# A change to a kernel

A Trainium2 kernel in raw Bass. Each change is traced through the code before it is run; then its result is given, and at the end why.

## The inputs

From the reference program:

~~~python
D_MODEL = 1024
BATCH = 1
SEQ = 256
DEPTH = 2
N_META = 16
BLOCK = 128
SSD_HEADS = 8
SSD_HEAD_DIM = 64
SSD_D = SSD_HEADS * SSD_HEAD_DIM
SSD_GROUPS = 2
SSD_STATE = 64
SSD_CONV = 4
SSD_CONV_DIM = SSD_D + 2 * SSD_GROUPS * SSD_STATE
FOX_HEADS = 4
FOX_HEAD_DIM = 64
FOX_D = FOX_HEADS * FOX_HEAD_DIM
MLA_HEADS = 4
MLA_Q_LORA = 256
MLA_KV_LORA = 128
MLA_NOPE = 64
MLA_ROPE = 32
MLA_V = 64
MLA_D = MLA_HEADS * MLA_V
ROPE_THETA = 10000.0
D_MIX = SSD_D + FOX_D + MLA_D
IN_SIZES = [SSD_D, SSD_CONV_DIM, SSD_HEADS,
            FOX_D, FOX_D, FOX_D, FOX_HEADS,
            MLA_Q_LORA, MLA_KV_LORA, MLA_ROPE]
N_IN = sum(IN_SIZES)
IN_SPLITS = [int(s) for s in np.cumsum(IN_SIZES)[:-1]]
D_FF = 2816
ALPHA = (2 * DEPTH) ** 0.25
BETA = (8 * DEPTH) ** -0.25
EPS = 1e-5
POOL_WIDTH = D_MODEL // 4
FOURIER_WIDTH = D_MODEL // 4
ATTN_WIDTH = D_MODEL // 2
POOL_WINDOWS = (2, 4, 8, 16)
N_POOL_GROUPS = len(POOL_WINDOWS)
POOL_GROUP_DIM = POOL_WIDTH // N_POOL_GROUPS
def setup_inputs(seed=0):
    out = dict(first_inputs(seed))
    for name, value in second_inputs(seed + 1).items():
        if name != "x":
            out[name + "_2"] = value
    return out
def setup_inputs(seed=0):
    import zlib
    import numpy as np
    out = dict(_drawn_inputs(seed))
    spreads = {}
    factors = {'conv_b': 3.887,
     'd_skip': 8.0,
     'ssd_norm_g': 5.646,
     'mla_q_norm_g': 8.0,
     'mla_kv_norm_g': 8.0,
     'lam_k1_2': 5.152,
     'lam_k2_2': 8.0}
    for name, (base, spread) in spreads.items():
        noise = np.random.default_rng([zlib.crc32(name.encode()), seed]).standard_normal(out[name].shape)
        drawn = base * np.exp(spread * noise) if base else spread * noise
        out[name] = __import__('jax').numpy.asarray(drawn.astype(out[name].dtype))
    for name, factor in factors.items():
        out[name] = (out[name] * factor).astype(out[name].dtype)
    return out
~~~

## The kernel

This version passes the check below. Parts that the changes do not touch are left out, as marked.

~~~python
from collections import namedtuple
from contextlib import ExitStack
import numpy as np
import concourse.bass as bass
from concourse import mybir
F32 = mybir.dt.float32
F32R = mybir.dt.float32r
ALU = mybir.AluOpType
ACT = mybir.ActivationFunctionType
AX_X = mybir.AxisListType.X
P = 128
D = 1024
# ... lines 13 to 16 left out
T1 = SEQ + N_META
# ... lines 18 to 37 left out
MISC, CKV, CQ0, XBC0, Z0 = 0, 1, 2, 4, 15
FQ, FK, FV = (10, 13), (11, 14), (12, 19)
SSD_HEADS, FOX_HEADS, MLA_HEADS, HD, ROPE = 8, 4, 4, 64, 32
CONV = 4
# ... lines 42 to 48 stand in the diff
TILES = [(0, 128), (128, 128), (256, 16)]
TRI = [0, 272, 416]
TRI_W = [T1 - t for t, _ in TILES]
# ... lines 52 to 62 left out
P1 = {}
_n = 0
for _name, _w in (("ln1g", 8), ("ln1b", 8), ("ln2g", 8), ("ln2b", 8), ("ln3g", 8), ("ln3b", 8), ("convw", 24),
                  ("convb", 6), ("dskip", 4), ("ssdg", 4), ("qg", 2), ("kvg", 1), ("rowbias", 1), ("rowsign", 1),
                  ("alog", 1), ("firstg", 8), ("uq", 2 * 384), ("ukv", 512)):
    P1[_name] = _n
# ... lines 69 to 80 left out
ATT_SCALE = 64 ** -0.5
HALF = T2 // 2 + 1
CC = {}
# ... lines 84 to 90 stand in the diff
CC_W = _n
CC_FIRST = CC["band"]
AL_W = ATT_HEADS * 2 * 256
CONSTS_W = CC_W + AL_W
def shape_constants():
    c = np.zeros((P, CONSTS_W), np.float32)
    def put(name, a, rows=slice(0, P)):
        a = np.asarray(a, np.float64).astype(np.float32)
        c[rows, CC[name]:CC[name] + a.shape[1]] = a
    put("ident", np.eye(P))
    put("onesD", np.full((P, P), 1.0 / D))
    put("ones256", np.full((P, P), 1.0 / 256))
    put("ones128", np.full((P, P), 1.0 / 128))
    r32 = np.zeros((32, 32))
    for i in range(16):
# ... lines 106 to 125 stand in the diff
                                 for (t, _), kw in zip(QTILES, KEYS)], axis=1))
    put("eps1", np.full((P, 1), EPS1))
    put("eps2", np.full((P, 1), EPS2))
    put("one", np.ones((P, 1)))
    band = np.zeros((4, 256, 256))
    for g, w in enumerate(POOL_WINDOWS):
        for t in range(256):
            lo, hi = max(t - w // 2, 0), min(t + w - w // 2, 256)
            band[g, lo:hi, t] += 1.0 / (hi - lo)
            band[g, t, t] -= 1.0
    put("band", band.reshape(4, 2, P, 256).transpose(2, 0, 1, 3).reshape(P, -1))
# ... lines 137 to 139 left out
    put("cs", np.cos(ang) * once)
    put("ss", np.where(t[:, None] == P, 0.0, np.sin(ang)))
# ... lines 142 to 144 left out
    put("ccos", np.kron(np.eye(2), np.cos(ang) * ortho))
    put("csin", np.kron(np.eye(2), -np.sin(ang) * ortho))
# ... lines 147 to 149 left out
    c[:, CC_W:] = np.concatenate([(-sl / ATT_SCALE * absd).reshape(2, P, 256).transpose(1, 0, 2).reshape(P, -1)
# ... lines 151 to 154 left out
        self.sem, self.per_layer, self.start = sem, per_layer, start
    def at(self, layer, n):
        return layer * self.per_layer + (n + self.start)
def build(nc, hidden0, w_up, w_down, w_in1, w_out1, w_in2, w_out2, prm1, prm2, consts, out):
    with ExitStack() as ctx:
        def sb(name, shape, dt=F32):
            return ctx.enter_context(nc.sbuf_tensor(name, shape, dt))
        def sem(name):
            return ctx.enter_context(nc.semaphore(name))
        def signal(name, per_layer, start=0):
            return Signal(sem(name), per_layer, start)
        LINE = 16
        raw = sb("raw", [P, 2, 2 * W_WIDE])
        w_hi = sb("w_hi", [P, 2, 2 * W_WIDE], F32R)
        sb("gap", [P, 2 * LINE])
        w_lo = sb("w_lo", [P, 2, 2 * W_WIDE], F32R)
        sb("gap0", [P, LINE])
        x_hi_all = sb("x_hi", [P, KD * X_PITCH + 2 * LINE], F32R)
        sb("gap1", [P, 2 * LINE])
        x_lo_all = sb("x_lo", [P, KD * X_PITCH], F32R)
        sb("gap2", [P, LINE])
        rstd = sb("rstd", [P, T1])
        h = sb("h", [P, KD, T1])
        pj = sb("pj", [P, IN1, T1])
# ... lines 179 to 181 left out
        plain = nc.alloc_sbuf_tensor_at("plain", [P, PLAIN_W], F32R, offset=nc.sbuf_base - (IN1 * T1 - PLAIN_AT) * 4)
        silu = sb("silu", [P, 2, T1])
        prod = sb("prod", [P, 2, T1])
        prm = sb("prm", [P, PRM_W])
        cst = sb("cst", [P, CC_W])
        std = sb("std", [P, 2, T1])
        h_sum = sb("h_sum", [P, T1])
        sq_sum = sb("sq_sum", [P, T1])
        neg_mean = sb("neg_mean", [P, T1])
        kept = sb("kept", [P, 2 * KD])
        small = sb("small", [P, 96])
        HID_HI_W, HID_LO_W = NF * T1 + 4 * LINE, NF * T1 + LINE
        HID_HI_T2, HID_LO_T2 = 3 * LINE, LINE
        hid_hi_all = sb("hid_hi", [P, HID_HI_W], F32R)
        hid_lo_all = sb("hid_lo", [P, HID_LO_W], F32R)
# ... lines 197 to 202 stand in the diff
            n = int(np.prod(shape))
            a = scr[:, used[0]:used[0] + n]
            used[0] += n
            assert used[0] <= SCRATCH
            if len(shape) == 2:
                a = a.rearrange("p (a b) -> p a b", a=shape[0])
            if len(shape) == 3:
                a = a.rearrange("p (a b c) -> p a b c", a=shape[0], b=shape[1])
            return a
        def con(name, w=128, rows=slice(0, P)):
            return cst[rows, CC[name]:CC[name] + w]
        def par(table, name, k=0, w=1, rows=slice(0, P)):
            return prm[rows, table[name] + k:table[name] + k + w]
# ... lines 216 to 232 left out
        def offset(n, T):
# ... lines 234 to 317 left out
        proj_ready = signal("proj_ready", IN1)
        rows_u = signal("rows_u", 1)
        rows_ln = signal("rows_ln", 1)
        rows_ready = signal("rows_ready", 1)
        mla_sq = signal("mla_sq", 1)
        mla_sum = signal("mla_sum", 1)
# ... lines 324 to 329 stand in the diff
        ukv_done = signal("ukv_done", 1)
        qn_ready = signal("qn_ready", 1)
        kv_ready = signal("kv_ready", 1)
# ... lines 333 to 389 left out
        xc = take(6, T1)
        xtok = take(3, 512)
        tok_cum = take(3, 64)
        tok_dt = take(3, 64)
        vfox = take(3, 256)
        vmla = take(3, 256)
        cqn = take(3, T1)
        qn = take(2, T1)
        qr = take(T1)
        kn = take(2, T1)
        kr = take(T1)
        qraw = take(T1)
        row_u = take(T1)
        row_l = take(T1)
        row_sp = take(T1)
# ... lines 405 to 410 stand in the diff
        decays = cst[:, CC_FIRST:CC_FIRST + SSD_HEADS * S_W].rearrange("p (h w) -> p h w", h=SSD_HEADS)
        gmask = cst[:, CC_FIRST + SSD_HEADS * S_W:CC_FIRST + (SSD_HEADS + 2) * S_W].rearrange("p (g w) -> p g w", g=2)
        assert CC_FIRST + (SSD_HEADS + 2) * S_W <= CC_W
        used[0] = HID_HI_T2 + KD * T2
# ... lines 415 to 421 left out
        prob2 = take(2, 4, T2)
        attn = take(2, 2, T2)
        atok = take(2, T2)
        used[0] = HID_HI_W + HID_LO_T2 + KD * T2
        vtok = take(2, 512)
        attn_t = take(2, 2, T2)
        sqo = take(4, T2)
        poolm = take(2, T2)
# ... lines 430 to 435 left out
        ROWS = slice(ROW0, P)
        head_rows = lambda hh: slice(64 * (hh % 2), 64 * (hh % 2) + 64)
# ... lines 438 to 463 left out
        def _(sp):
# ... lines 465 to 506 left out
            for c, (k0, k1) in enumerate(OUT_PARTS):
                sp.wait_ge(out_ready, c + 1)
                sp.dma_start(out[:, k0:k1, :], pj[:, k0:k1, 0:T2]).then_inc(stored, 16)
            sp.wait_ge(stored, 16 * len(OUT_PARTS))
        @block.tensor
        def _(pe):
# ... lines 513 to 638 left out
            def level_variance(norm, T):
                pe.wait_ge(sq_summed, norm + 1)
                mm(ps[:, 7, 0:T], con("onesD"), sq_sum[:, 0:T], start=True, stop=True).then_inc(square_mean, 1)
            def mean(norm, T):
                pe.wait_ge(h_summed, norm + 1)
                mm(ps[:, 6, 0:T], con("onesD"), h_sum[:, 0:T], start=True, stop=True).then_inc(mean_ready, 1)
            def variance_of_parts(norm, T):
# ... lines 646 to 648 left out
                mm(ps[:, 7, 0:T], con("onesD"), squares[KD - 1][:, 0:T], start=False, stop=True).then_inc(square_mean, 1)
            def mean_of_parts(norm, T):
# ... lines 651 to 653 left out
                mm(ps[:, 6, 0:T], con("onesD"), h[:, KD - 1, T1 - T:T1], start=False, stop=True).then_inc(mean_ready, 1)
            def rms_mean_square(norm):
                pe.wait_ge(sq_summed, norm + 3 * DEPTH)
                mm(ps[:, 7, 0:T2], con("onesD"), sq_sum[:, 0:T2], start=True, stop=True).then_inc(var_ready, 1)
            def last_mean_square():
# ... lines 659 to 661 left out
                mm(ps[:, 7, 0:T2], con("onesD"), pj[:, 2 * KD - 1, 0:T2], start=False, stop=True).then_inc(var_ready, 1)
# ... lines 663 to 694 left out
            def mixer1(l, turn0, event):
# ... lines 696 to 705 left out
                def latent_sums():
                    pe.wait_ge(mla_sq.sem, mla_sq.at(l, 1))
                    mm(ps[:, 6, 0:T1], con("ones128"), lat_sq[:, 0, :], start=True, stop=True)
# ... lines 709 to 718 stand in the diff
                    for i, (t, n) in enumerate(TILES):
                        for r, src in enumerate((row_cum, row_sp)):
                            c = (2 * i + r) * 64
                            last = tr(ps[0:n, 7, c:c + 64], src[ROWS, t:t + n], ident[ROWS, ROWS])
# ... lines 723 to 744 left out
                def rotate_queries():
                    pe.wait_ge(kv_ready.sem, kv_ready.at(l, 1))
                    mm(ps[:, 5, m0:T1], con("rot"), qraw[:, m0:T1], start=True, stop=True).then_inc(qrot_done.sem, 1)
# ... lines 748 to 754 left out
                def ssd_g():
                    pe.wait_ge(tok_ready.sem, tok_ready.at(l, 2))
                    for i, (t, n) in enumerate(TILES):
                        for g in range(2):
                            rows = slice(64 * g, 64 * g + 64)
# ... lines 760 to 780 left out
                def ssd_sums():
                    pe.wait_ge(proj_scaled.sem, proj_scaled.at(l, 19))
                    pe.wait_ge(y_taken.sem, y_taken.at(l, 4))
                    for g in range(2):
                        pe.wait_ge(sqy_ready.sem, sqy_ready.at(l, g + 1))
                        for c in range(2):
                            last = mm(ps[:, YSS_BANK[g], 0:T1], con("ones256"), ssd_sq[g][:, c, :], start=c == 0, stop=c == 1)
                    last.then_inc(yss_ready.sem, 1)
                def fox_values(c):
                    pe.wait_ge(proj_ready.sem, proj_ready.at(l, FV[c] + 1))
# ... lines 791 to 794 left out
                    for i, (t, n) in enumerate(TILES):
                        last = tr(ps[0:n, V_BANK, P * i:P * i + P], pj[:, FV[c], t:t + n], ident)
                    last.then_inc(vf_t.sem, 1)
                def att_s(pair):
                    if pair == 0:
                        pe.wait_ge(kr_ready.sem, kr_ready.at(l, 1))
                        pe.wait_ge(qr_ready.sem, qr_ready.at(l, 1))
                    else:
                        pe.wait_ge(nm_ready.sem, nm_ready.at(l, 2 * pair))
# ... lines 804 to 809 stand in the diff
                        return ps[0:QTILES[i][1], PAIR_BANK + e, S_COL[i]:S_COL[i] + KEYS[i]]
                    for i in order:
                        (t, n), kw = QTILES[i], KEYS[i]
                        for e, n_ in enumerate(heads):
                            hr = head_rows(n_)
                            if fox:
                                q, k = pj[hr, FQ[half], t:t + n], pj[hr, FK[half], 0:kw]
                            else:
                                q, k = qn[hr, half, t:t + n], kn[hr, half, 0:kw]
                            mm(dst(i, e), q, k, start=i == 2, stop=False)
                    for i in order[::-1]:
                        (t, n), kw = QTILES[i], KEYS[i]
                        for e, n_ in enumerate(heads):
                            if not fox:
                                r0 = ROPE * (2 * half + e)
# ... lines 825 to 832 stand in the diff
                    pe.wait_ge(p_ready.sem, p_ready.at(l, pair + 1))
                    if pair == 0:
                        pe.wait_ge(g_masked.sem, g_masked.at(l, 1))
                    else:
                        pe.wait_ge(pt_ready.sem, pt_ready.at(l, pair))
                    ends = slice(64, P)
# ... lines 839 to 851 left out
                def att_o(pair):
# ... lines 853 to 859 left out
                    v, half = vfox if pair % 2 else vmla, pair // 2
                    heads = [(ps[64 * e:64 * e + 64, O_BANK[pair], :], ptr[:, e, :],
                              slice(HD * (2 * half + e), HD * (2 * half + e) + HD)) for e in range(2)]
# ... lines 863 to 920 left out
            def mixer2(l, turn0, event, norm):
# ... lines 922 to 925 left out
                def feature_sums():
# ... lines 927 to 931 left out
                    mm(ps[:, 6, 510:512], con("ccos"), pj[:, F0:F0 + 2, 0], start=True, stop=True).then_inc(pq_done.sem, 1)
# ... lines 933 to 1094 left out
        def _(act):
            fn = nc.scalar.activation
            def hi_unit(j, u, width, place=TIGHT):
                if width == W_NARROW:
                    fn(narrow_at(w_hi, place, j, u), narrow_raw(j, u), ACT.Copy).then_inc(hi_done, 1)
                else:
                    c = slice(u * width, (u + 1) * width)
                    fn(w_hi[:, j, c], raw[:, j, c], ACT.Copy).then_inc(hi_done, 1)
# ... lines 1103 to 1122 left out
            def first_cast(it, j, T):
# ... lines 1124 to 1126 left out
                fn(hid_of(T)[0][:, f, 0:T], src, ACT.Copy).then_inc(first_casts, 1)
# ... lines 1128 to 1159 left out
            def closing_gain(k):
                fn(pj[:, k, 0:T2], h[:, k, T1 - T2:T1], ACT.Identity, scale=par(P2, "nextg", k)).then_inc(gained, 1)
# ... lines 1162 to 1264 left out
            def level_up(q, turn0, level, T):
                def unit_hi(it, j, u, width, used):
                    act.wait_ge(raw_landed[j], (turn0 + it) * 16 + 16)
                    act.wait_ge(unit_used, used)
                    hi_unit(j, u, width, level_place(T))
                def pair(it, j, width):
# ... lines 1271 to 1275 left out
                    fn(silu[:, j, 0:T], silu[:, j, 0:T], ACT.Silu, bias=offset(2 * j, T)).then_inc(silu_done, 1)
# ... lines 1277 to 1281 left out
                    fn(hid_of(T)[0][:, f, 0:T], prod[:, j:j + 1, 0:T], ACT.Copy).then_inc(cast_done, 1)
# ... lines 1283 to 1306 left out
            def crossing_norm(norm, next_turn, T):
                act.wait_ge(mean_ready, norm + 1)
                fn(neg_mean[:, 0:T], ps[:, 6, 0:T], ACT.Copy, scale=-1.0).then_inc(mean_negated, 1)
# ... lines 1310 to 1353 left out
            def mixer1(l, turn0):
                def weights(unit):
                    hi_next(turn0 * 4 + unit, BESIDE_274 if unit < IN1 else TIGHT)
                def bias(i):
                    act.wait_ge(proj_scaled.sem, proj_scaled.at(l, i + 1))
                    kept_tokens = pj[:, i, first_token(l, i):T1]
                    fn(kept_tokens, kept_tokens, ACT.Identity, bias=wblk[:, i:i + 1]).then_inc(proj_ready.sem, 1)
                def rows():
                    act.wait_ge(rows_u.sem, rows_u.at(l, 1))
                    fn(row_l[ROWS, :], row_u[ROWS, :], ACT.Abs)
                    act.drain()
                    fn(row_l[ROWS, :], row_l[ROWS, :], ACT.Exp, scale=-1.0)
# ... lines 1366 to 1371 stand in the diff
                def latent_rstd():
                    act.wait_ge(mla_ss.sem, mla_ss.at(l, 1))
                    fn(std[:, :, :], ps[:, 5:7, 0:T1], ACT.Ln, bias=con("eps1", 1))
                    act.drain()
                    fn(std[:, :, :], std[:, :, :], ACT.Exp, scale=-0.5).then_inc(mla_rstd.sem, 1)
                def seed(c):
                    act.drain()
                    fn(xc[:, c, :], pj[:, XBC0 + c, :], ACT.Identity, bias=par(P1, "convb", c),
                       scale=par(P1, "convw", CONV * c + CONV - 1)).then_inc(conv_seed.sem, 1)
                def queries():
                    act.wait_ge(uq_done.sem, uq_done.at(l, 1))
                    m0 = first_token(l, FQ[0])
                    fn(qn[:, :, m0:T1], ps[:, 5:7, m0:T1], ACT.Copy)
                    fn(qraw[:, m0:T1], ps[:, 7, m0:T1], ACT.Copy).then_inc(qn_ready.sem, 1)
# ... lines 1386 to 1390 left out
                def gates():
                    for i in range(Z0, Z0 + 4):
                        act.wait_ge(proj_scaled.sem, proj_scaled.at(l, i + 1))
                        kept_tokens = pj[:, i, first_token(l, i):T1]
                        fn(kept_tokens, kept_tokens, ACT.Silu, bias=wblk[:, i:i + 1]).then_inc(proj_ready.sem, 1)
                    load_log_exp()
                def decay_pair(pair):
# ... lines 1398 to 1405 left out
                    both = decays[:, 2 * pair:2 * pair + 2, :]
                    fn(both, both, ACT.Exp, scale=-1.0).then_inc(decay.sem, 1)
# ... lines 1408 to 1414 left out
                def pt_copy(pair):
# ... lines 1416 to 1418 left out
                    fn(ptr[:, :, 0:PT_META], ps[:, T_BANK:T_BANK + 2, 0:PT_META], ACT.Copy)
                    c = slice(PT_META if Q_FIRST[l] == 0 else PT_END1, PT_W)
                    fn(ptr[0:N_META, :, c], ps[0:N_META, T_BANK:T_BANK + 2, c], ACT.Copy).then_inc(pt_ready.sem, 1)
                def o_high(pair):
# ... lines 1423 to 1428 left out
                    fn(cat1(T)[0][:, O_SLOT[pair], 0:T], src, ACT.Copy).then_inc(cat_hi.sem, 1)
# ... lines 1430 to 1432 left out
                def ssd_rstd():
                    act.wait_ge(yss_ready.sem, yss_ready.at(l, 1))
                    for g in range(2):
                        fn(std[:, g, :], ps[:, YSS_BANK[g], 0:T1], ACT.Ln, bias=con("eps1", 1))
# ... lines 1437 to 1442 left out
                            .then_inc(h_ready, 1)
                def ssd_high(c):
                    act.wait_ge(ssd_cat.sem, ssd_cat.at(l, c + 1))
# ... lines 1446 to 1451 stand in the diff
                rows()
                weights(6)
                bias(3)
# ... lines 1455 to 1525 left out
            def mixer2(l, turn0):
# ... lines 1527 to 1531 left out
                def halves(bank):
# ... lines 1533 to 1536 left out
                def f_tokens():
                    act.wait_ge(pq_done.sem, pq_done.at(l, 1))
                    fn(first_row, ps[:, 6, 510:512], ACT.Copy)
                    fn(pq, ps[:, 5, :].rearrange("p (e d) -> p e d", e=4), ACT.Copy).then_inc(pq_ready.sem, 1)
# ... lines 1541 to 1546 left out
                def fourier_high():
                    act.wait_ge(f3_done.sem, f3_done.at(l, 1))
                    fn(cat_hi2[:, 2:4, :], halves(6), ACT.Copy).then_inc(cat2_hi.sem, 2)
                def a_tokens():
                    act.wait_ge(a_t.sem, a_t.at(l, 1))
                    fn(atok, halves(7), ACT.Copy).then_inc(a_tok.sem, 1)
                def window_means():
                    act.wait_ge(pm_done.sem, pm_done.at(l, 1))
                    fn(poolm, halves(5), ACT.Copy).then_inc(pm_ready.sem, 1)
# ... lines 1556 to 1572 left out
                def at_copy(hh):
# ... lines 1574 to 1576 left out
                    fn(attn_t[:, hh % 2, :, :], halves(T2_BANK), ACT.Copy).then_inc(at2_ready.sem, 1)
# ... lines 1578 to 1588 left out
                def att_high(hh):
                    act.wait_ge(att_cat.sem, att_cat.at(l, hh + 1))
                    fn(cat_hi2[:, 4 + hh, :], pj[:, Q[hh], 0:T2], ACT.Copy).then_inc(cat2_hi.sem, 1)
# ... lines 1592 to 1637 left out
            def opening(landed, k0, k1, done, pieces):
                act.wait_ge(landed, 16)
                for u in range(2):
                    fn(first_part(w_hi, u, k0, k1), first_part(raw, u, k0, k1), ACT.Copy).then_inc(done, 1)
                for i in pieces:
                    act.wait_ge(h_in[i], 16)
                    for k in range(*H_PIECES[i]):
                        fn(x1_hi[:, k, 0:T1], h[:, k, :], ACT.Copy).then_inc(xh_first, 1)
# ... lines 1646 to 1651 left out
            for l in range(DEPTH):
                t0, q, r0 = l * TURNS1, l * 2, l * 3
                T = OUT_T[l]
                if l == 0:
                    up(q, t0 + SEC1["ffn1"], T1, place=OPENING)
                else:
# ... lines 1658 to 1663 stand in the diff
                before_level_out_proj(t0 + SEC1["out"], r0 + 1, "ln2g", "ln2b", T)
                level_norm(r0 + 1, t0 + SEC1["ffn2"], T)
                level_up(q + 1, t0 + SEC1["ffn2"], LEVEL_UP[q + 1], T)
# ... lines 1667 to 1692 left out
        def _(dve):
# ... lines 1694 to 1697 left out
            def lo_unit(turn, j, u, width, place=TIGHT):
# ... lines 1699 to 1704 left out
                v.tensor_tensor(dst, src, high.bitcast(F32), ALU.subtract).then_inc(lo_done, 1)
# ... lines 1706 to 1709 left out
            def up(q, turn0, T, *last_waits, crossing=False, place=TIGHT):
                ha, hb = hid_of(T)
                def take(it, j):
                    gate, upb, half = ps[:, 2 * j, :], ps[:, 2 * j + 1, :], prod[:, j, 0:T]
                    dve.wait_ge(unit_used, turn0 * 4 + it * 4 + (2 * j + 1 + START))
                    v.tensor_tensor(silu[:, j, 0:T], gate[:, 0:T], rstd[:, 0:T], ALU.mult).then_inc(gate_ready, 1)
                    dve.wait_ge(unit_used, turn0 * 4 + it * 4 + (2 * j + 2 + START))
                    v.scalar_tensor_tensor(out=half, in0=upb[:, 0:T], scalar=0.5, in1=rstd[:, 0:T],
                                           op0=ALU.mult, op1=ALU.mult).then_inc(up_free, 1)
# ... lines 1719 to 1730 left out
                def give(it, j):
                    half = prod[:, j, 0:T]
# ... lines 1733 to 1858 left out
            def level_up(q, turn0, level, T):
# ... lines 1860 to 1867 left out
                def pair(it, j, width):
                    gate, upb, half = ps[:, 2 * j, :], ps[:, 2 * j + 1, :], prod[:, j, 0:T]
# ... lines 1870 to 1991 left out
            def crossing_up(turn0, T):
# ... lines 1993 to 1999 left out
                def level(j):
                    gate, upb, half = ps[:, 2 * j, :], ps[:, 2 * j + 1, :], prod[:, j, 0:T]
# ... lines 2002 to 2009 left out
                def scale_level(j):
                    half = prod[:, j, 0:T]
                    dve.drain()
                    v.tensor_tensor(silu[:, j, 0:T], silu[:, j, 0:T], rstd[:, 0:T], ALU.mult)
                    last = v.scalar_tensor_tensor(out=half, in0=half, scalar=0.5, in1=rstd[:, 0:T], op0=ALU.mult, op1=ALU.mult)
                    if j == 1:
                        last.then_inc(pairs_levelled, 1)
                def finish(j):
                    half = prod[:, j, 0:T]
                    for dst, n in ((silu[:, j, 0:T], 2 * j), (half, 2 * j + 1)):
# ... lines 2020 to 2041 left out
            def mixer1(l, turn0):
                def row_arguments():
# ... lines 2044 to 2049 stand in the diff
                                           op0=ALU.max, op1=ALU.add)
                    dve.drain()
                    v.tensor_scalar(row_u[ROWS, :], row_sp[ROWS, :], acoef[ROWS, :], -1.0, ALU.mult, ALU.mult)
                    dve.drain()
                    v.tensor_tensor_scan(row_cum[ROWS, :], con("one", 1, ROWS).broadcast_to([P - ROW0, T1]),
                                         row_u[ROWS, :], 0.0, ALU.mult, ALU.add).then_inc(rows_ready.sem, 1)
                def latents():
                    dve.wait_ge(mla_rstd.sem, mla_rstd.at(l, 1))
                    for b in range(3):
                        src, gain = (CQ0 + b, par(P1, "qg", b)) if b < 2 else (CKV, par(P1, "kvg"))
                        last = v.scalar_tensor_tensor(out=cqn[:, b, :], in0=pj[:, src, :], scalar=gain,
                                                      in1=std[:, b // 2, :], op0=ALU.mult, op1=ALU.mult)
                    last.then_inc(cqn_ready.sem, 1)
                def rotate(dst, plain, bank, ready, m):
                    v.tensor_tensor(rot_t[:, 0, m:T1], plain[:, m:T1], con("cos", T1)[:, m:T1], ALU.mult)
                    v.tensor_tensor(rot_t[:, 1, m:T1], ps[:, bank, m:T1], con("sin", T1)[:, m:T1], ALU.mult)
                    dve.drain()
                    v.tensor_tensor(dst[:, m:T1], rot_t[:, 0, m:T1], rot_t[:, 1, m:T1], ALU.add).then_inc(ready.sem, 1)
                def rotary_key():
                    dve.wait_ge(kr_raw.sem, kr_raw.at(l, 1))
                    rotate(kr, ps[:, 3, 0:T1], 4, kr_ready, 0)
# ... lines 2071 to 2079 left out
                def convolution(c):
                    dve.wait_ge(conv_seed.sem, conv_seed.at(l, c + 1))
                    for d in range(1, CONV):
                        last = v.scalar_tensor_tensor(out=xc[:, c, d:T1], in0=pj[:, XBC0 + c, 0:T1 - d],
# ... lines 2084 to 2089 left out
                def token_rows():
                    dve.wait_ge(rows_t.sem, rows_t.at(l, 1))
                    rows = ps[:, 7, 0:384].rearrange("p (i r c) -> p i r c", i=3, r=2)
# ... lines 2093 to 2095 left out
                    v.tensor_copy(tok_dt[0:16, 2, :], rows[0:16, 2, 1, :]).then_inc(tokrow_ready.sem, 1)
# ... lines 2097 to 2137 left out
                def gate(c):
                    dve.drain()
                    dve.wait_ge(proj_ready.sem, proj_ready.at(l, Z0 + 4))
                    m = first_token(l, Z0)
                    v.tensor_tensor(xc[:, c, m:T1], xc[:, c, m:T1], pj[:, Z0 + c, m:T1], ALU.mult).then_inc(yz_ready.sem, 1)
# ... lines 2143 to 2149 left out
                def maxima(n_):
# ... lines 2151 to 2154 left out
                    for i, (t, n) in list(enumerate(QTILES))[Q_FIRST[l]:]:
                        c = slice(S_COL[i], S_COL[i] + KEYS[i])
                        last = v.tensor_tensor_reduce(out=prob[0:n, s, c], in0=ps[0:n, PAIR_BANK + n_ % 2, c],
                                                      in1=con("after", S_W)[0:n, c],
                                                      scale=-(FOX_SCALE if n_ // 2 % 2 else MLA_SCALE), scalar=3.0e38,
# ... lines 2160 to 2171 left out
                def o_low(pair):
# ... lines 2173 to 2175 left out
                    v.tensor_tensor(cat1(T)[1][:, k, 0:T], src, cat1(T)[0][:, k, 0:T].bitcast(F32), ALU.subtract).then_inc(x_ready, 1)
                def ssd_low(c):
                    dve.wait_ge(cat_hi.sem, cat_hi.at(l, SSD_SLOT + c + 1))
                    T, k = OUT_T[l], SSD_SLOT + c
                    v.tensor_tensor(cat1(T)[1][:, k, 0:T], pj[:, c, T1 - T:T1], cat1(T)[0][:, k, 0:T].bitcast(F32), ALU.subtract)\
                        .then_inc(x_ready, 1)
                def ssd_norm(c):
                    v.scalar_tensor_tensor(out=pj[:, c, :], in0=xc[:, c, :], scalar=par(P1, "ssdg", c),
                                           in1=std[:, c // 2, :], op0=ALU.mult, op1=ALU.mult).then_inc(ssd_cat.sem, 1)
                scale(0)
# ... lines 2186 to 2191 stand in the diff
                weights(6)
                row_sums()
                scale(4)
# ... lines 2195 to 2285 left out
            def mixer2(l, turn0):
# ... lines 2287 to 2301 left out
                def fourier_low():
                    dve.wait_ge(cat2_hi.sem, cat2_hi.at(l, 2))
                    v.tensor_tensor(cat_lo2[:, 2:4, :], ps[:, 6, :].rearrange("p (a t) -> p a t", a=2),
                                    cat_hi2[:, 2:4, :].bitcast(F32), ALU.subtract).then_inc(x_ready, 2)
                def pool_low():
                    dve.wait_ge(cat2_hi.sem, cat2_hi.at(l, KD))
                    for b in range(2):
                        v.scalar_tensor_tensor(out=cat_lo2[:, b, :], in0=ps[:, 1, 256 * b:256 * b + T2],
                                               scalar=par(P2, "pscale", b), in1=cat_hi2[:, b, :].bitcast(F32),
                                               op0=ALU.mult, op1=ALU.subtract).then_inc(x_ready, 1)
# ... lines 2312 to 2344 left out
                def att_low(hh):
                    dve.wait_ge(cat2_hi.sem, cat2_hi.at(l, 2 + hh + 1))
                    v.tensor_tensor(cat_lo2[:, 4 + hh, :], pj[:, Q[hh], 0:T2], cat_hi2[:, 4 + hh, :].bitcast(F32),
                                    ALU.subtract).then_inc(x_ready, 1)
# ... lines 2349 to 2412 left out
            def opening(k0, k1, hi, lo, pieces):
                for u in range(2):
                    dve.wait_ge(hi, u + 1)
                    v.tensor_tensor(first_part(w_lo, u, k0, k1), first_part(raw, u, k0, k1),
                                    first_part(w_hi, u, k0, k1).bitcast(F32), ALU.subtract).then_inc(lo, 1)
# ... lines 2418 to 2473 left out
            for k0, k1 in OUT_PARTS:
                dve.wait_ge(gained, k1)
                part = pj[:, k0:k1, 0:T2]
# ... lines 2477 to 2479 left out
        def _(pool):
# ... lines 2481 to 2493 left out
            def rms_norm_sums(norm, n_chunks=KD):
                for k in range(1, n_chunks):
                    pool.wait_ge(rms_sq, norm * KD + (k + 1))
                    last = nc.gpsimd.tensor_tensor(sq_sum[:, 0:T2], pj[:, KD, 0:T2] if k == 1 else sq_sum[:, 0:T2],
                                                   pj[:, KD + k, 0:T2], ALU.add)
# ... lines 2499 to 2501 left out
            def fold_tokens(l):
                pool.wait_ge(proj2_ready.sem, proj2_ready.at(l, F0 + 2))
                early_half, late_half = pj[:, F0:F0 + 2, 1:P + 1], pj[:, F0:F0 + 2, T2 - 1:P - 1:-1]
                nc.gpsimd.tensor_tensor(fold[:, 0, :, :], early_half, late_half, ALU.add)
                nc.gpsimd.tensor_tensor(fold[:, 1, :, :], early_half, late_half, ALU.subtract).then_inc(folded.sem, 1)
# ... lines 2507 to 2512 stand in the diff
                    pool.wait_ge(spread, l * 16 * len(TILES))
                for e, row in enumerate(ROW_GROUP):
                    nc.gpsimd.dma_start(row_copy[:, e, :], row_cum[row:row + SSD_HEADS // 2, :]).then_inc(rows_copied, 16)
# ... lines 2516 to 2531 left out
            for l in range(DEPTH):
                T = OUT_T[l]
                if l > 0:
                    pool.wait_ge(prm1_free, l)
                nc.gpsimd.dma_start(prm[:, 0:P1_W], prm1[l]).then_inc(prm_in, 16)
# ... lines 2537 to 2542 stand in the diff
            pool.wait_ge(rms_sq, KD)
            for n, (dst, src, w) in enumerate(CONST_PARTS):
# ... lines 2545 to 2553 left out
def blocks_of(w, n_chunks):
    k, n = w.shape
    return w.reshape(n_chunks, P, n // P, P).transpose(2, 1, 0, 3).reshape(n // P, P, n_chunks * P)
def in_pairs(b):
    n, p, w = b.shape
    return b.reshape(n // 2, 2, p, w).transpose(0, 2, 1, 3).reshape(n // 2, p, 2 * w)
def columns(v):
    return v.reshape(-1, P).T
def kernel(**inputs):
# ... lines 2563 to 2567 left out
    w_up = np.zeros((len(ffn) * NF + PAD_PAIRS, P, 2 * W_NARROW), f32)
    w_down = np.zeros((len(ffn) * KD, P, 2 * W_WIDE), f32)
# ... lines 2570 to 2573 left out
    hd2 = HD + ROPE
    w_in1, prm1, prm2 = [], np.zeros((DEPTH, P, P1_W), f32), np.zeros((DEPTH, P, P2_W), f32)
    for l in range(DEPTH):
        w = a["w_in"][l]
# ... lines 2578 to 2586 stand in the diff
        def put(table, dst, name, v):
            dst[:, table[name]:table[name] + v.shape[1]] = v
        for name, key in (("ln1g", "ln1_g"), ("ln1b", "ln1_b"), ("ln2g", "ln2_g"), ("ln2b", "ln2_b"), ("ln3g", "ln3_g"),
                          ("ln3b", "ln3_b"), ("convb", "conv_b"), ("ssdg", "ssd_norm_g"), ("qg", "mla_q_norm_g"),
                          ("kvg", "mla_kv_norm_g")):
            put(P1, p, name, columns(a[key][l]))
        put(P1, p, "firstg", columns(a["ffn1_norm_2"][0]))
        put(P1, p, "convw", a["conv_w"][l].reshape(CONV, 6, P).transpose(2, 1, 0).reshape(P, 6 * CONV))
# ... lines 2595 to 2603 stand in the diff
        put(P1, p, "uq", uq.reshape(2, P, 384).transpose(1, 0, 2).reshape(P, -1))
        ukv = a["mla_w_ukv"][l].reshape(P, MLA_HEADS, 2 * HD)
        put(P1, p, "ukv", np.concatenate([ukv[:, :, :HD].reshape(P, -1), ukv[:, :, HD:].reshape(P, -1)], axis=1))
        p = prm2[l]
        last = l == DEPTH - 1
        put(P2, p, "mixg", columns(a["mix_norm_2"][l]))
        put(P2, p, "ffn2g", columns(a["ffn2_norm_2"][l]))
        put(P2, p, "nextg", columns(a["final_norm_2"] if last else a["ffn1_norm_2"][l + 1]))
        put(P2, p, "pscale", columns(a["pool_scale_2"][l]))
        put(P2, p, "headg", columns(a["attn_head_norm_2"][l]))
# ... lines 2614 to 2616 left out
        put(P2, p, "lamq", np.broadcast_to(np.concatenate([a["lam_q1_2"][l], a["lam_q2_2"][l]]), (P, 128)))
        put(P2, p, "lamk", np.broadcast_to(np.concatenate([a["lam_k1_2"][l], a["lam_k2_2"][l]]), (P, 128)))
        put(P2, p, "poolw", a["pool_w_2"][l].reshape(2, P, 64).transpose(1, 0, 2).reshape(P, -1))
        put(P2, p, "fourw", a["fourier_w_2"][l].reshape(2, P, 256).transpose(1, 0, 2).reshape(P, -1))
# ... lines 2621 to 2623 left out
    columns2 = np.zeros(IN2, int)
# ... lines 2625 to 2631 left out
    arrays = {
        "hidden0": np.ascontiguousarray(hidden.T.reshape(KD, P, T1).transpose(1, 0, 2)),
# ... lines 2634 to 2651 left out
~~~

## The check

Each version is built for the chip and then run in the instruction-level simulator with its race detector on. The run must end, and the outputs must be finite and agree with the reference within bounds. A version can fail by a data race, a semaphore race, a deadlock, NaN or inf, wrong values, a read of memory that it has not written, or a refusal by the build. The simulator fills memory that was never written with NaN and refuses most reads of bytes that still belong to an earlier tile. The race detector takes semaphore waits and drains, with what follows from them, as order. Queue order serves between TensorE's matmuls and transposes, except in the row-tile case below; on another engine it does not order a compute instruction's write after an earlier compute instruction's read, whatever the distance. It also counts as data races, when nothing orders them, two engines on one PSUM bank and 32-partition quadrant, reads included; two matmuls from different row tiles of one tiling mode into one bank and quadrant; and two Pool instructions in which different Q7 cores both read or both write the same 16 partitions, the cores being counted from each operand's start partition. A wait on an engine's compute instruction covers its earlier compute instructions. Most reads of SBUF or PSUM bytes last written under another tensor's name are refused, padding included.

## Change 1, to the kernel above

~~~diff
--- before.py
+++ after.py
@@ -42,7 +42,7 @@
 LOG_EXP_SET = 6
 ROW0 = 64
 ROW_GROUP = (64, 96)
-FOX_ROW = 4
+FOX_ROW, FOX_LOW = 4, 8
 MLA_SCALE = float(np.float32((HD + ROPE) ** -0.5))
 FOX_SCALE = HD ** -0.5
 MASK = -1e30
@@ -84,7 +84,7 @@
 _n = 0
 for _name, _w in (("ident", 128), ("onesD", 128), ("ones256", 128), ("ones128", 128), ("eps1", 1), ("eps2", 1), ("one", 1),
                   ("after", 432), ("tri", 432), ("rot", 128), ("rep", 128), ("reprot", 128), ("cos", T1), ("sin", T1),
-                  ("sel", 6 * 128), ("band", 4 * 2 * 256), ("cs", 132), ("ss", 132), ("ccos", 128), ("csin", 128),
+                  ("lowrow", 6 * 128), ("band", 4 * 2 * 256), ("cs", 132), ("ss", 132), ("ccos", 128), ("csin", 128),
                   ("rest", 1784)):
     CC[_name] = _n
     _n += _w
@@ -106,20 +106,20 @@
         r32[16 + i, i] = -1.0
         r32[i, 16 + i] = 1.0
     put("rot", np.kron(np.eye(4), r32))
-    put("rep", np.tile(np.eye(32), (1, 4)), slice(0, 32))
-    put("reprot", np.tile(r32, (1, 4)), slice(0, 32))
+    put("rep", np.tile(np.eye(32), (2, 4)), slice(0, 64))
+    put("reprot", np.tile(r32, (2, 4)), slice(0, 64))
     inv = (1.0 / (10000.0 ** (np.arange(0, ROPE, 2, dtype=np.float32) / np.float32(ROPE)))).astype(np.float32)
     ang = (np.arange(T1, dtype=np.float32)[:, None] * inv[None, :]).astype(np.float32).astype(np.float64)
     idx = (np.arange(P) % 32) % 16
     put("cos", np.cos(ang).T[idx])
     put("sin", np.sin(ang).T[idx])
-    sel = np.zeros((P, 6, 128))
+    sel = np.zeros((P, 2, 128))
     for row in ROW_GROUP:
-        for pair in range(4):
-            sel[row + pair, pair] = 1.0
         for pair in range(2):
-            sel[row + FOX_ROW + pair, 4 + pair] = -1.0 / FOX_SCALE
-    put("sel", sel.reshape(P, -1))
+            sel[row + FOX_ROW + pair, pair] = 1.0 / FOX_SCALE
+            sel[row + FOX_LOW + pair, pair] = -1.0 / FOX_SCALE
+        c[row + FOX_LOW:row + FOX_LOW + 2, CC["lowrow"]] = 1.0
+    put("rep", sel.reshape(P, -1)[ROW0:P], slice(ROW0, P))
     a = np.arange(P)
     put("tri", np.concatenate([np.where(np.arange(w)[None, :] >= a[:, None], 1.0, 0.0) for w in TRI_W], axis=1))
     put("after", np.concatenate([np.where(np.arange(kw)[None, :] > t + a[:, None], MASK, 0.0)
@@ -197,6 +197,7 @@
         SCRATCH = HID_HI_W + HID_LO_W
         hid_at = nc.sbuf_base - SCRATCH * 4
         scr = nc.alloc_sbuf_tensor_at("scratch", [P, SCRATCH], F32, offset=hid_at)
+        exact = sb("exact", [P, 2 * P], F32R)
         ps = ctx.enter_context(nc.psum_tensor("ps", [P, 8, 512], F32))
         used = [0]
         def take(*shape):
@@ -324,6 +325,9 @@
         mla_ss = signal("mla_ss", 1)
         mla_rstd = signal("mla_rstd", 1)
         cqn_ready = signal("cqn_ready", 1)
+        key_high = signal("key_high", 1)
+        key_halves = signal("key_halves", 1)
+        fox_halves = signal("fox_halves", 1)
         kr_raw = signal("kr_raw", 1)
         kr_ready = signal("kr_ready", 1)
         uq_done = signal("uq_done", 1)
@@ -405,6 +409,8 @@
         row_cum = take(T1)
         prob = take(4, S_W)
         ptr = take(2, PT_W)
+        halves = nc.alloc_sbuf_tensor_at("halves", [P, T1], F32R, offset=hid_at + used[0] * 4)
+        take(T1)
         rot_t = prob.rearrange("p a w -> p (a w)")[:, 3 * T1:5 * T1].rearrange("p (a t) -> p a t", a=2)
         lat_sq = prob.rearrange("p a w -> p (a w)")[:, 0:3 * T1].rearrange("p (a t) -> p a t", a=3)
         ssd_sq = (silu, prod)
@@ -709,10 +715,10 @@
                     pe.wait_ge(mla_sum.sem, mla_sum.at(l, 1))
                     mm(ps[:, 5, 0:T1], con("ones256"), lat_sq[:, 1, :], start=True, stop=True).then_inc(mla_ss.sem, 1)
                 def rotary_key():
-                    pe.wait_ge(proj_ready.sem, proj_ready.at(l, MISC + 1))
-                    krope = pj[0:ROPE, MISC, :]
-                    mm(ps[:, 3, 0:T1], con("rep", rows=slice(0, ROPE)), krope, start=True, stop=True)
-                    mm(ps[:, 4, 0:T1], con("reprot", rows=slice(0, ROPE)), krope, start=True, stop=True)\
+                    pe.wait_ge(key_halves.sem, key_halves.at(l, 1))
+                    both = slice(0, 2 * ROPE)
+                    mm(ps[:, 3, 0:T1], exact[both, 0:P], halves[both, :], start=True, stop=True)
+                    mm(ps[:, 4, 0:T1], exact[both, P:2 * P], halves[both, :], start=True, stop=True)\
                         .then_inc(kr_raw.sem, 1)
                 def token_rows():
                     pe.wait_ge(rows_ready.sem, rows_ready.at(l, 1))
@@ -804,6 +810,7 @@
                     fox, half = pair % 2 == 1, pair // 2
                     if fox:
                         pe.wait_ge(proj_ready.sem, proj_ready.at(l, FK[half] + 1))
+                        pe.wait_ge(fox_halves.sem, fox_halves.at(l, 1))
                     heads = (2 * pair, 2 * pair + 1)
                     order = (2, 1, 0)[:3 - Q_FIRST[l]]
                     def dst(i, e):
@@ -825,8 +832,7 @@
                                 q, k = qr[r0:r0 + ROPE, t:t + n], kr[r0:r0 + ROPE, 0:kw]
                             else:
                                 rr = slice(ROW_GROUP[e], ROW_GROUP[e] + 32)
-                                c0 = P * (4 + half)
-                                q, k = con("sel", 6 * P)[rr, c0:c0 + n], row_cum[rr, 0:kw]
+                                q, k = exact[rr, P * half:P * half + n], halves[rr, 0:kw]
                             last = mm(dst(i, e), q, k, start=False, stop=i == 2)
                     last.then_inc(s_ready.sem, 1)
                 def att_t(pair):
@@ -1366,6 +1372,10 @@
                     fn(acoef[ROWS, :], par(P1, "alog", rows=ROWS), ACT.Exp)
                     act.drain()
                     fn(row_l[ROWS, :], row_l[ROWS, :], ACT.Ln, bias=con("one", 1, ROWS)).then_inc(rows_ln.sem, 1)
+                def key_high_part():
+                    act.drain()
+                    both = slice(0, 2 * ROPE)
+                    fn(halves[both, :], pj[both, MISC, :], ACT.Copy).then_inc(key_high.sem, 1)
                 def latent_squares():
                     act.drain()
                     fn(lat_sq, pj[:, CKV:CKV + 3, :], ACT.Square).then_inc(mla_sq.sem, 1)
@@ -1446,6 +1456,7 @@
                     fn(cat1(OUT_T[l])[0][:, SSD_SLOT + c, 0:OUT_T[l]], pj[:, c, T1 - OUT_T[l]:T1], ACT.Copy).then_inc(cat_hi.sem, 1)
                 weights(4)
                 bias(0)
+                key_high_part()
                 bias(1)
                 weights(5)
                 bias(2)
@@ -1658,6 +1669,8 @@
                     level_up(q, t0 + SEC1["ffn1"], LEVEL_UP[q], T1)
                 act.wait_ge(consts_in, 16)
                 act.wait_ge(prm_in, l * 16 + 16)
+                if l == 0:
+                    fn(exact[:, :], con("rep", 2 * P), ACT.Copy)
                 before_mixer_down(t0 + SEC1["ffn1"] + UP_T, r0, T1)
                 level_norm(r0, t0 + SEC1["in"], T1)
                 mixer1(l, t0 + SEC1["in"])
@@ -2044,6 +2057,11 @@
                     dve.wait_ge(proj_ready.sem, proj_ready.at(l, MISC + 1))
                     v.tensor_scalar(row_u[ROWS, :], pj[ROWS, MISC, :], par(P1, "rowbias", rows=ROWS),
                                     par(P1, "rowsign", rows=ROWS), ALU.add, ALU.mult).then_inc(rows_u.sem, 1)
+                def key_low_part():
+                    dve.wait_ge(key_high.sem, key_high.at(l, 1))
+                    c = slice(ROPE, 2 * ROPE)
+                    v.tensor_tensor(halves[c, :], pj[c, MISC, :], halves[c, :].bitcast(F32), ALU.subtract)\
+                        .then_inc(key_halves.sem, 1)
                 def row_sums():
                     dve.wait_ge(rows_ln.sem, rows_ln.at(l, 1))
                     v.scalar_tensor_tensor(out=row_sp[ROWS, :], in0=row_u[ROWS, :], scalar=0.0, in1=row_l[ROWS, :],
@@ -2186,6 +2204,7 @@
                 scale(1)
                 weights(4)
                 row_arguments()
+                key_low_part()
                 scale(2)
                 weights(5)
                 scale(3)
@@ -2507,6 +2526,13 @@
             def latent_sum(l):
                 pool.wait_ge(mla_sq.sem, mla_sq.at(l, 1))
                 nc.gpsimd.tensor_tensor(lat_sq[:, 1, :], lat_sq[:, 1, :], lat_sq[:, 2, :], ALU.add).then_inc(mla_sum.sem, 1)
+            def fox_rows(l):
+                pool.wait_ge(rows_ready.sem, rows_ready.at(l, 1))
+                nc.gpsimd.tensor_copy(halves[ROWS, :], row_cum[ROWS, :])
+                pool.drain()
+                nc.gpsimd.scalar_tensor_tensor(out=halves[ROWS, :], in0=row_cum[ROWS, :], scalar=con("lowrow", 1, ROWS),
+                                               in1=halves[ROWS, :].bitcast(F32), op0=ALU.mult, op1=ALU.subtract)\
+                    .then_inc(fox_halves.sem, 1)
             def spread_rows(l):
                 pool.wait_ge(rows_ready.sem, rows_ready.at(l, 1))
                 if l > 0:
@@ -2537,6 +2563,7 @@
                 level_sums(l * 3, T1)
                 latent_sum(l)
                 spread_rows(l)
+                fox_rows(l)
                 residual(l)
                 level_sums(l * 3 + 1, T)
                 level_sums(l * 3 + 2, T, KD if l < DEPTH - 1 else KD - 1)
@@ -2578,9 +2605,11 @@
         z, xbc, dt, fq, fk, fv, fr, cq, ckv, kr = np.split(w, np.cumsum([512, 768, 8, 256, 256, 256, 4, 256, 128])
                                                            .tolist(), axis=1)
         misc = np.zeros((D, P), f32)
-        misc[:, 0:ROPE] = kr
+        misc[:, 0:ROPE], misc[:, ROPE:2 * ROPE] = kr, kr
         for e, row in enumerate(ROW_GROUP):
-            misc[:, row:row + 4], misc[:, row + FOX_ROW:row + FOX_ROW + 2] = dt[:, e::2], fr[:, e::2]
+            misc[:, row:row + 4] = dt[:, e::2]
+            for at in (row + FOX_ROW, row + FOX_LOW):
+                misc[:, at:at + 2] = fr[:, e::2]
         w_in1.append(in_pairs(blocks_of(np.concatenate([misc, ckv, cq, xbc, fq[:, :P], fk[:, :P], fv[:, :P],
                                                         fq[:, P:], fk[:, P:], z, fv[:, P:]], axis=1), KD)))
         p = prm1[l]
@@ -2595,9 +2624,10 @@
         put(P1, p, "dskip", columns(np.repeat(a["d_skip"][l], HD)))
         for e, row in enumerate(ROW_GROUP):
             p[row:row + 4, P1["rowbias"]] = a["dt_bias"][l][e::2]
-            p[row + FOX_ROW:row + FOX_ROW + 2, P1["rowbias"]] = a["fox_f_b"][l][e::2]
+            for at in (row + FOX_ROW, row + FOX_LOW):
+                p[at:at + 2, P1["rowbias"]] = a["fox_f_b"][l][e::2]
+                p[at:at + 2, P1["rowsign"]] = -1.0
             p[row:row + 4, P1["rowsign"]] = 1.0
-            p[row + FOX_ROW:row + FOX_ROW + 2, P1["rowsign"]] = -1.0
             p[row:row + 4, P1["alog"]] = a["a_log"][l][e::2]
         uq = a["mla_w_uq"][l].reshape(256, MLA_HEADS, hd2)
         uq = np.concatenate([uq[:, :, :HD].reshape(256, -1), uq[:, :, HD:].reshape(256, -1)], axis=1)
~~~

### Trace

1. Hunks, in order.
- FOX_LOW = 8 is added, and "sel" is renamed "lowrow" at the same 768 columns.
- "rep" and "reprot" rows 0-63 now hold the matrices twice. Rows 64-127 of those 256 columns hold the fox selectors, and one column of "lowrow" holds ones.
- New `exact` [P, 256] F32R, three signals, and `halves` [P, T1] F32R at a fixed address inside the scratch.
- PE `rotary_key` reads `exact`/`halves` into banks 3 and 4. `att_s` waits `fox_halves` and reads `exact`/`halves` in the fox branch.
- ACT: `key_high_part`, and a copy into `exact` at l == 0.
- DVE: `key_low_part`. Pool: `fox_rows`, called after `spread_rows`.
- Host: key weights twice in `misc`, forget weights, bias and sign also at row + 8.

2. Constants. `np.tile(np.eye(32), (2, 4))` is [64, 128], matching rows 0-63. `sel` is [P, 2, 128], flattened to 256 columns; its rows 64-127 go to CC["rep"]:+256, which spans "rep" and "reprot" because they are adjacent. Does this overwrite the key matrices? No, the partitions are disjoint. "lowrow" lies before "band", so `decays` (from CC_FIRST) does not overwrite it.

3. Fox arithmetic. `fox_rows` copies H = round(cum) to rows 64-127, drains, then writes cum * lowrow - H. On row 68, lowrow is 0, giving -H. On row 72 it is 1, giving cum - H, the low part. The selector gives +8 on row 68 and -8 on row 72, so the product is -8H - 8L = -8 cum, the old `-1.0 / FOX_SCALE` times row_cum. For half = 1 the rows are 69 and 73; for e = 1 they are 100 and 104, then 101 and 105. ±8 is exact. Signs agree.

4. Is row 72's cum the same as row 68's? `fr[:, e::2]` goes to both, and bias and sign go to both through `at`. "alog" is unset on both, so acoef is exp(0) = 1 on both. The scan runs over all ROWS, so they are equal. The other rows of each 32-row group meet selector zeros and finite sums.

5. Key arithmetic. Rows 0-31 and 32-63 of pj's MISC are equal by duplicated weight columns. ACT writes the rounded value to all 64 rows, then DVE replaces rows 32-63 by pj minus it. With the matrix repeated twice, K = 64 sums high plus low. Values agree to the split's precision.

6. Key ordering. `bias(0)` writes pj MISC on ACT; `act.drain()` opens `key_high_part`, closing the read after write. DVE waits `key_high.at(l, 1)` = l + 1. PE waits `key_halves.at(l, 1)` = l + 1. Each signal rises once a layer. The removed wait on `proj_ready` MISC + 1 is covered: the ACT increment of `key_high` follows `bias(0)`.

7. Could PE wait for a DVE step that needs later PE work? `key_low_part` stands after `weights(4)` and `row_arguments()`, before `scale(2)`. On ACT, `key_high_part` precedes `bias(1)` and needs only `scale(0)` and weight unit 4. The position of PE's `rotary_key` call is left out; its old operand came from the same first block, and `token_rows` needs the later `row_sums`. The printed lines show no cycle.

8. `exact`: who writes it, and when? ACT waits `consts_in` 16 and copies all 128 rows by 256 columns at l == 0. The first PE reader waits `key_halves`, reached through DVE from `key_high`, a later ACT instruction; a wait on an engine's compute instruction covers its earlier compute ones. Pool's reads of "lowrow" follow `rows_ready`, which follows ACT's `rows_ln`, also after that wait. Which columns the first constant load covers is left out, but "sel" at the same place was read in this mixer before.

9. `halves` aliases scratch bytes. Does any read meet bytes written under another name? Rows 0-63 are written by ACT as `halves`, rows 32-63 again by DVE, and rows 64-127 by Pool, each over all T1 columns, before the matching reads. `take(T1)` reserves the same bytes, so `prob`, `ptr` and `halves` are disjoint.

10. Does ACT's write overtake the FFN1 down projection reading hid_lo there? `bias(0)` waits `proj_scaled`, which DVE raises after reading the PE input projection, itself after the down matmuls on PE. For reuse after the attention, `s_ready` follows the PE reads, and the FFN2 hidden writes lie behind that chain. Layer 1's Pool write follows by the same path.

11. Pool legality. All operands are in SBUF. They start at partition 64, so copy and STT use the same cores on the same partitions; `pool.drain()` separates them. The Trainium skill warns that consecutive Pool instructions are no barrier between cores; the drain stands there. Pool's read of row_cum ends before `fox_halves`, which PE awaits in pair 1 and DVE follows through `s_ready`, so the next scan is ordered. Whether `spread_rows` holds a late wait is left out.

12. PE banks. Fox K = 32 matmuls start at rows 64 and 96, into PAIR_BANK and PAIR_BANK + 1. Do two row tiles of one mode share a bank? No; e fixes both row and bank, as the old selector operands did. Both operands are F32R, and kw, n and T1 are even. The start/stop flags are unchanged.

13. Scratch space. Takes before `ptr` sum to 10624 words; with `ptr` 2 * PT_W and `halves` 272 the end is 10896 + 2 * PT_W. SCRATCH is 22*272 + 64 + 22*272 + 16 = 12048. The assertion holds if PT_W is at most 576, a constant that is left out.

14. SBUF space. `exact` adds 1024 bytes. Several widths (W_WIDE, X_PITCH, PRM_W) are left out, so the total cannot be formed. With 1408, 274 and 1380 as plausible values it comes to about 211,900 of the about 208 KiB that the Trainium skill's SBUF page leaves usable: tight, and the main residual doubt. `exact` comes after the address of `scr` is taken, so `hid_at` does not shift.

15. Names. `halves` inside ACT's `mixer2` is a local function there; `mixer1` sees the tensor. DVE's in-place subtract has both inputs starting at partition 32, one quadrant.

16. Weighing. No certain fault appears. The riskiest access is PE's read of Pool-written `halves` in `att_s`, closed by `pe.wait_ge(fox_halves.sem, fox_halves.at(l, 1))`. A space refusal remains possible. The forecast is that the version passes.

Verdict before the run: it passes the check (chance of passing: 77 in 100).

### Result

The version was refused by the build.

~~~text
ValueError: I-15572: Engine Pool is invalid for TensorScalarPtr instruction. Must be DVE. A scalar_tensor_tensor runs only on the Vector engine (DVE), and the compiler refuses the program. Use nc.vector.scalar_tensor_tensor
  line 2678, in kernel: build(nc, *args)
  line 2498, in build: @block.gpsimd
  line 2566, in _: fox_rows(l)
  line 2533, in fox_rows: nc.gpsimd.scalar_tensor_tensor(out=halves[ROWS, :], in0=row_cum[ROWS, :], scalar=con("lowrow", 1, ROWS),
~~~

## Trying a fix

The build refuses the second instruction of `fox_rows`, line 2533 of the failing version. The message says that a `scalar_tensor_tensor` runs only on the Vector engine, while change 1 issues it as `nc.gpsimd.scalar_tensor_tensor` from the Pool block. Its operands are not the complaint. A repair can form `row_cum * lowrow - H` on DVE, or split it into legal Pool instructions, which would need spare memory for the product. DVE already writes `row_cum` in `row_sums`, so the rounding copy and the subtraction can follow the scan there, with a drain after each write that is read next. `rows_ready` stays on the scan and `fox_halves` moves to the DVE subtraction. The other new instruction of this kind of work, in `key_low_part`, already stands on DVE.

~~~diff
--- before.py
+++ after.py
@@ -2072,4 +2072,10 @@
                     v.tensor_tensor_scan(row_cum[ROWS, :], con("one", 1, ROWS).broadcast_to([P - ROW0, T1]),
                                          row_u[ROWS, :], 0.0, ALU.mult, ALU.add).then_inc(rows_ready.sem, 1)
+                    dve.drain()
+                    v.tensor_copy(halves[ROWS, :], row_cum[ROWS, :])
+                    dve.drain()
+                    v.scalar_tensor_tensor(out=halves[ROWS, :], in0=row_cum[ROWS, :], scalar=con("lowrow", 1, ROWS),
+                                           in1=halves[ROWS, :].bitcast(F32), op0=ALU.mult, op1=ALU.subtract)\
+                        .then_inc(fox_halves.sem, 1)
                 def latents():
                     dve.wait_ge(mla_rstd.sem, mla_rstd.at(l, 1))
@@ -2527,11 +2533,4 @@
                 pool.wait_ge(mla_sq.sem, mla_sq.at(l, 1))
                 nc.gpsimd.tensor_tensor(lat_sq[:, 1, :], lat_sq[:, 1, :], lat_sq[:, 2, :], ALU.add).then_inc(mla_sum.sem, 1)
-            def fox_rows(l):
-                pool.wait_ge(rows_ready.sem, rows_ready.at(l, 1))
-                nc.gpsimd.tensor_copy(halves[ROWS, :], row_cum[ROWS, :])
-                pool.drain()
-                nc.gpsimd.scalar_tensor_tensor(out=halves[ROWS, :], in0=row_cum[ROWS, :], scalar=con("lowrow", 1, ROWS),
-                                               in1=halves[ROWS, :].bitcast(F32), op0=ALU.mult, op1=ALU.subtract)\
-                    .then_inc(fox_halves.sem, 1)
             def spread_rows(l):
                 pool.wait_ge(rows_ready.sem, rows_ready.at(l, 1))
@@ -2564,5 +2563,4 @@
                 latent_sum(l)
                 spread_rows(l)
-                fox_rows(l)
                 residual(l)
                 level_sums(l * 3 + 1, T)
~~~

No Pool `scalar_tensor_tensor` remains at the printed places. The drains order the scan, the copy and the in-place subtraction, both inputs start at partition 64, and `fox_halves` still rises once a layer before PE reads. DVE has already passed `rows_ln`, which follows the constants' load. The refusal came while the Pool block was being traced, so the allocations had already been accepted. What remains is a race, a scratch alias on left-out lines, or a precision slip that the refusal hid. Chance of passing: 83 in 100.

The patched version passed the check.

The run confirms that the version builds and passes with the split on DVE; the patched version was not run on a chip. The patch cures the fault by removing the refused instruction. It gives up doing the fox split on Pool beside DVE's later work. The two added drains were not tested one by one. The work could also stay on Pool as two `tensor_tensor` calls, given spare memory, and with Pool's earlier and later compute from other start partitions ordered by a wait or an explicit drain.

## Why change 1 failed

The engine and the opcode decide this case: `scalar_tensor_tensor` is accepted on DVE only. The rule comes from the message itself, and the operands' places play no part, so the refusal comes on every build. Before the change the printed lines kept to it: each `scalar_tensor_tensor` was issued from DVE code, and the printed Pool compute was `nc.gpsimd.tensor_tensor`.

On a chip. The build refuses this version, so no program exists and nothing reaches a chip.

The trace in hindsight. Step 11 went wrong. Under the heading "Pool legality" it says "All operands are in SBUF" and then treats start partitions and the drain. It tested memory and cores, and assumed without checking that Pool accepts `scalar_tensor_tensor`. The change was the first in the printed code to put the fused form with a scalar operand on Pool. Step 16 inherits the omission: it finds "No certain fault" and leaves only space as a possible refusal, while the opcode made the refusal certain.

Its test of cores was also incomplete. It compared only the two instructions of `fox_rows` and left out `latent_sum`, whose operands start at partition 0 while those of the copy start at 64, so that different cores write partitions 64-127. Whether an earlier wait ordered that pair cannot be told from the printed lines. The patched version has no Pool write to `halves`, so the question falls away there.

Step 14 called space "the main residual doubt" on widths it supplied itself. The patched version keeps `exact` and passes, so space was not a fault. The arithmetic of step 3 holds, and the patched version keeps it.

To carry over. When a change puts an instruction on an engine that does not issue it elsewhere in the kernel, check that this engine accepts that opcode, not only where its operands lie; a `scalar_tensor_tensor` is refused on Pool.
